# A change to a kernel

A Trainium2 kernel in raw Bass for eight cores. Each change is traced through the code before it is run; then its result is given, and at the end why.

## The inputs

From the reference program:

~~~python
D_MODEL = 1024
BATCH = 8
SEQ = 2048
DEPTH = 1
DEC_BATCH = 128
DEC_SEQ = 1
PAST_LEN = 16384
PAGE_SIZE = 128
MIX_WIDTH = D_MODEL
POOL_WINDOWS = (2, 4, 8, 16)
POOL_GROUPS = len(POOL_WINDOWS)
POOL_WIDTH = MIX_WIDTH // 2
POOL_GC = POOL_WIDTH // POOL_GROUPS
POOL_HIST = max(POOL_WINDOWS) - 1
CONV_WIDTH = MIX_WIDTH - POOL_WIDTH
CONV_HEADS = 8
CONV_K = 3
IN_COLS = POOL_WIDTH + 3 * CONV_WIDTH
D_FF = 2816
PLE_DIM = 256
EPS = 1e-6
kernel_name = "hybrid_pool_shortconv_convffn_step"
def setup_inputs(seed: int = 0) -> dict:
    key = jax.random.key(seed)
    ks = iter(jax.random.split(key, 32))
    f32 = jnp.float32
    nrm = lambda shape, s=1.0: (jax.random.normal(next(ks), shape, f32) * s)
    gain = lambda shape: 1.0 + 0.05 * jax.random.normal(next(ks), shape, f32)
    return {
        "x_prompt": nrm((BATCH, SEQ, D_MODEL)),
        "x_sample": nrm((DEC_BATCH, DEC_SEQ, D_MODEL)),
        "state_pool": nrm((DEPTH, DEC_BATCH, POOL_HIST, POOL_WIDTH)),
        "state_conv": nrm((DEPTH, DEC_BATCH, CONV_K - 1, CONV_WIDTH)),
        "state_ffn": nrm((DEPTH, DEC_BATCH, CONV_K - 1, 2 * D_FF)),
        "p_prompt": nrm((DEPTH, BATCH, SEQ, PLE_DIM)),
        "p_sample": nrm((DEPTH, DEC_BATCH, DEC_SEQ, PLE_DIM)),
        "g_mix": gain((DEPTH, D_MODEL)),
        "w_in": nrm((DEPTH, D_MODEL, IN_COLS), D_MODEL ** -0.5),
        "w_pool": nrm((DEPTH, POOL_GROUPS, POOL_GC, POOL_GC), POOL_GC ** -0.5),
        "pool_scale": gain((DEPTH, POOL_WIDTH)),
        "conv_w": nrm((DEPTH, CONV_K, CONV_WIDTH), CONV_K ** -0.5),
        "conv_b": nrm((DEPTH, CONV_WIDTH), 0.02),
        "w_out": nrm((DEPTH, MIX_WIDTH, D_MODEL), MIX_WIDTH ** -0.5),
        "g_ffn": gain((DEPTH, D_MODEL)),
        "w_up": nrm((DEPTH, D_MODEL, 2 * D_FF), D_MODEL ** -0.5),
        "ffn_conv_w": nrm((DEPTH, CONV_K, 2 * D_FF), CONV_K ** -0.5),
        "ffn_conv_b": nrm((DEPTH, 2 * D_FF), 0.02),
        "w_down": nrm((DEPTH, D_FF, D_MODEL), D_FF ** -0.5),
        "g_ple": gain((DEPTH, D_MODEL)),
        "w_ple_gate": nrm((DEPTH, D_MODEL, D_MODEL), D_MODEL ** -0.5),
        "w_ple_proj": nrm((DEPTH, PLE_DIM, D_MODEL), PLE_DIM ** -0.5),
        "g_final": gain((D_MODEL,)),
    }
~~~

## The kernel

This version passes the check below. Parts that the changes do not touch are left out, as marked.

~~~python
import numpy as np
from contextlib import ExitStack
import concourse.bass as bass
import concourse.mybir as mybir
from concourse.bass_utils import run_bass_kernel_spmd
F32 = mybir.dt.float32
F32R = mybir.dt.float32r
AF = mybir.ActivationFunctionType
ALU = mybir.AluOpType
NCORES = 8
NPROMPT = 2048
NS = 16
BW = 416
BN = (416, 416, 416, 408, 408)
BO = (0, 416, 832, 1248, 1656)
NBLK = 5
LASTB = 4
NPR_LAST = BN[LASTB] - NS
TILES = ((0, 1, 2), (3, 4))
# ... lines 20 to 26 left out
ROWW = 432
NSCR = 9
# ... lines 29 to 31 left out
NRS = 5
EPS = 1e-6
GM, GF, GP, GFIN, PSC, CW, CB, FW, FB, NV = 0, 8, 16, 24, 32, 36, 48, 52, 184, 228
# ... lines 35 to 43 left out
    def tick(self, *name):
        self.n += 1
        assert name not in self.at, name
        self.at[name] = self.n
        return 1
# ... lines 49 to 56 left out
    def wait_ge(self, sem, count):
        if self.seen.get(sem.name, 0) < count:
            self.seen[sem.name] = count
            self.e.wait_ge(sem, count)
# ... lines 61 to 72 left out
def pair_of(subs, b):
    return next(S for S in subs if b in S)
def down_groups(t):
    return ((0, 1), (2, 3), (4, 5), (6, 7)) if t == 0 else ((0, 1, 2), (3, 4), (5, 6), (7,))
PROJ_AT = ({(1, 0): (((0, 1), 0),), (1, 1): (((0, 1), 1),), (2, 0): (((2,), 0),), (2, 1): (((2,), 1),),
# ... lines 78 to 85 stand in the diff
PROJ_ORDER = (0, 1, 2, 4, 5, 6, 3, 7)
X4S = (4, 5, 6, 7)
GSQ = (0, 1, 2, 3, 6, 7, 0, 1)
FOLDED = (("mix", 3), ("mix", 4), ("fin", 2))
PLACE = (0, 1, 2, 3, 4, 5, 1, 3)
# ... lines 91 to 96 left out
X_PIECE = {0: (0, 0, 1, 1, 2, 2, 3, 3), 1: (4, 4, 4, 4, 5, 5, 8, 8), 2: (6,) * 4 + (7,) * 4, 3: (11,) * 8, 4: (10,) * 8}
def sums_len(g):
    return 2 + g
def chained(kind, b):
    return kind in ("ffn", "ple") and b not in (2, LASTB)
def norm_plan():
# ... lines 103 to 109 stand in the diff
    return out
NORMS = norm_plan()
class Homes:
    def __init__(self):
        self.bank, self.bank_before = {}, {}
        self.scr, self.scr_before = {}, {}
        self.root, self.root_before = {}, {}
# ... lines 117 to 121 left out
    def take_banks(self, n, *name):
        for i in list(self.cool):
            self.cool[i] -= n
            if self.cool[i] <= 0:
                del self.cool[i]
        p = self.next["ps"]
        for _ in range(16):
            if n == 2 and p % 2:
                p = (p + 1) % 8
            if not any((p + i) in self.held or (p + i) in self.cool for i in range(n)):
                break
            p = (p + 1) % 8
        else:
            raise AssertionError("banks")
        self.next["ps"] = (p + n) % 8
        self.bank[name] = p
        self.bank_before[name] = tuple(self.had.get(("ps", p + i)) for i in range(n))
        for i in range(n):
            self.had["ps", p + i] = name
        return p
    def hold_stat(self, *name):
        for c in (7, 6, 5, 4):
            if c not in self.held:
                self.held.add(c)
                self.bank[("st",) + name] = c
                self.bank_before[("st",) + name] = (self.had.get(("ps", c)),)
                self.had["ps", c] = ("st",) + name
                return
        raise AssertionError("stat banks")
    def rest_stat(self, *name):
        c = self.bank[("st",) + name]
        self.held.discard(c)
        self.cool[c] = 5
    def ring(self, what, n):
        s = self.next[what]
        for _ in range(n):
# ... lines 158 to 162 left out
    def take_scr(self, *name, keep=False):
        s = self.ring("scr", NSCR)
        self.scr[name] = s
        self.scr_before[name] = self.had.get(("scr", s))
        self.had["scr", s] = name
        if keep:
            self.kept["scr"].add(s)
# ... lines 170 to 172 left out
    def take_root(self, *name):
        s = self.ring("rs", NRS)
        self.root[name] = s
        self.root_before[name] = self.had.get(("rs", s))
        self.had["rs", s] = name
        self.kept["rs"].add(s)
    def give_root(self, *name):
        self.kept["rs"].discard(self.root[name])
    def walk(self):
# ... lines 182 to 189 stand in the diff
            for pi in range(3):
                for n, (j, S) in enumerate(up_order(t, pi)):
                    for q in range(2):
                        self.take_banks(len(S), "up", q, j, S)
                        if pi == 0 and n == 0 and q == 0:
                            self.rest_stat("ffn", TILES[t][-1])
                        self.take_scr("up", q, j, S)
# ... lines 197 to 214 left out
            for bi, b in enumerate(TILES[t]):
                self.hold_stat("ple", b)
                if t == 0 and bi == 1:
                    self.hold_stat("mix", 4)
                self.walk_proj(t, "pd", b)
            for bi, b in enumerate(TILES[t]):
                self.walk_gate(t, bi, b)
# ... lines 222 to 239 stand in the diff
                        pass
    def sums(self, S, g):
        self.take_scr("sum0", S, g, keep=True)
        self.take_scr("sum1", S, g, keep=True)
        yield
        for _ in range(g):
# ... lines 246 to 284 left out
        for _ in more:
# ... lines 286 to 288 left out
        bi = blks.index(b)
# ... lines 290 to 328 left out
def build_pass(found):
    nc = bass.Bass("TRN2", target_bir_lowering=False, dynamic_dma_scratch_size=2048)
    homes = Homes()
    PE, ACT, DVE, POOL = (Tally(found and found[i]) for i in range(4))
# ... lines 333 to 364 left out
    with es:
        def sb(name, shape, dt=F32):
            return es.enter_context(nc.sbuf_tensor(name, shape, dt))
# ... lines 368 to 370 left out
        SCR = sb("SCR", [128, NSCR, 2, ROWW])
        WS = sb("WS", [128, NW, WCOL], F32R)
        RS = sb("RS", [128, NRS, BW])
# ... lines 374 to 376 left out
        EPSV = sb("EPSV", [128, 1])
# ... lines 378 to 387 left out
        PS = es.enter_context(nc.psum_tensor("PS", [128, 8, 512], F32))
        def sem(name):
            return es.enter_context(nc.semaphore(name))
        pe_done, act_done, dve_done, pool_done = (sem(n + "_done") for n in ("pe", "act", "dve", "pool"))
        vec_landed, wp_landed, state_landed, side_out = (
            sem(n) for n in ("vec_landed", "wp_landed", "state_landed", "side_out"))
        x_landed = [sem("x_landed%d" % i) for i in range(12)]
# ... lines 395 to 398 left out
        RAW = R[:, RSLOT[3], :, :].rearrange("p k c -> p (k c)")
        U2 = RAW[:, 0:4 * ROWW].rearrange("p (g c) -> p g c", g=4)
        X4 = SCR[:, 4:8, :, :].rearrange("p s b c -> p (s b) c")
        def vcol(c):
            return VEC[:, c:c + 1]
        def r_at(b, k):
            return R[:, RSLOT[b], k, 0:BN[b]]
        def r_wide(S, k):
            return R[:, RSLOT[S[0]]:RSLOT[S[0]] + len(S), k, 0:BN[S[0]]]
        def h_at(b, k, halo=0):
            return H[:, k, HBASE[b] - halo:HBASE[b] + BN[b]]
        def g_at(b, k):
            o = GSLOT[b] * BW
            return GB[:, k, o:o + BN[b]]
# ... lines 413 to 415 left out
        def scr(i, S, a=0, z=None):
            z = BN[S[0]] if z is None else z
            return SCR[:, i, 0:len(S), 16 + a:16 + z]
        def psv(bank, S, a=0, z=None):
            z = BN[S[0]] if z is None else z
            return PS[:, bank:bank + len(S), a:z]
        def row(S, g, a, z, bi=0, nb=1):
            if S == (2,):
                return U2[:, g:g + 1, 16 + a:16 + z]
            return SCR[:, homes.scr["row", S, g], bi:bi + nb, 16 + a:16 + z]
        def sq_at(kind, b, k):
            if (kind, b) in FOLDED:
                return place_at(kind, b, PLACE[k])
            if kind == "fin":
                o = GSLOT[b] * BW
                return GB[:, GSQ[k], o:o + BN[b]]
            return h_at(b, k)
# ... lines 433 to 442 left out
        def root_at(kind, b):
            if (kind, b) in homes.root:
                return RS[:, homes.root[kind, b], 0:BN[b]]
            return PS[:, homes.bank["st", kind, b], 0:BN[b]]
        def stat_at(kind, b):
            return PS[:, homes.bank["st", kind, b], 0:BN[b]]
        def terms(kind, b):
            if (kind, b) in FOLDED:
                return [("sum", add) for add in last_adds(kind, b)]
            pairs = NORMS[kind, b][0]
# ... lines 453 to 460 left out
        def pe_program(e):
            w = Lane(e)
            ones_taken = {}
            def unit(t, u):
                i = t * NUNIT + u
                w.wait_ge(w_landed[i % NW], 16 * (i // NW + 1))
                return i
# ... lines 468 to 479 left out
            def side_by_side(groups, b, nk, rhs, ready, halo=0, order=None, after=None, late=0):
                order = order or tuple(range(nk))
                early, half = groups[:len(groups) - late], nk // 2
                steps = [(i, early) for i in range(half)] + [(i, groups[-late:]) for i in range(half if late else 0)]
                for i, now in steps + [(i, groups) for i in range(half, nk)]:
                    k = order[i]
                    for name, S, u in now:
                        lhs = w_at(u, nk)
                        for bi, c in enumerate(S):
                            if i == 0:
                                bank_free(name, bi)
                            ready(c, k)
                            ins = e.matmul(PS[:, homes.bank[name] + bi, 0:BN[c] + halo], lhs[:, k, :], rhs(c, k),
                                           start=i == 0, stop=i == nk - 1)
                        if i == nk - 1:
                            ins.then_inc(pe_done, PE.tick(*name))
                            PE.also("unit", u)
                    if after and i in after:
                        after[i]()
            def group(name, S, u, nk, rhs, ready, halo=0, mid=None):
                lhs = w_at(u, nk)
                for bi, c in enumerate(S):
                    bank_free(name, bi)
                    for k in range(nk):
                        ready(c, k)
                        ins = e.matmul(PS[:, homes.bank[name] + bi, 0:BN[c] + halo], lhs[:, k, :], rhs(c, k),
                                       start=k == 0, stop=k == nk - 1)
                        if bi == len(S) - 1 and k == nk - 1:
                            ins.then_inc(pe_done, PE.tick(*name))
                            PE.also("unit", u)
                    if bi == 0 and mid:
                        mid()
            def ones(kind, b, n=8):
                todo = terms(kind, b)
                i = ones_taken.get((kind, b), 0)
                for what, m in todo[i:i + n]:
# ... lines 516 to 528 left out
                    else:
                        w.wait_ge(act_done, ACT("sq", kind, b, m))
                    rhs = place_at(kind, b, m[0]) if what == "sum" else sq_at(kind, b, 2 * m if what == "pair" else m)
                    e.matmul(stat_at(kind, b), ONES[:, :], rhs, start=i == 0,
                             stop=i == len(todo) - 1).then_inc(pe_done, PE.tick("one", kind, b, i))
                    i += 1
                    if i == len(todo):
                        PE.also("stat", kind, b)
                ones_taken[kind, b] = i
            def h_rhs(halo):
                return lambda c, k: h_at(c, k, halo)
            def h_ready(kind, halo=None):
                def ready(c, k):
                    if halo and c in (0, 3):
# ... lines 543 to 560 stand in the diff
                for bi, c in enumerate(S):
                    bank_free(name, bi)
                    w.wait_ge(dve_done, DVE("sum_end", S, g))
# ... lines 564 to 570 stand in the diff
                        group(("cg", j, S), S, unit(t, u), 8, h_rhs(2), ready, halo=2)
                        group(("hv", j, S), S, unit(t, u + 1), 8, h_rhs(2), ready, halo=2)
                        for S_, g in PROJ_AT[t].get((j, si), ()):
                            pool_projection(S_, g)
                        group(("bg", j, S), S, unit(t, u + 2), 8, h_rhs(0), ready)
            def closing(t, b):
                def ready_sums():
                    ones("ffn", b)
# ... lines 579 to 581 left out
            def out_stage(t):
                def ready(c, k):
# ... lines 584 to 598 left out
            def up_stage(t, pi):
                ready = h_ready("ffn", (None, "hsf")[t])
# ... lines 601 to 606 left out
            def g_ready(t, pi):
                def ready(c, k):
# ... lines 609 to 611 left out
            def down_stage(t, pi):
                ready = g_ready(t, pi)
                nk = PARTS[pi][1] - PARTS[pi][0]
                for gi, ocs in enumerate(down_groups(t)):
                    for S in SUBS[t]:
                        if gi == 0:
                            side_by_side([(("dn", pi, oc, S), S, unit(t, DN0[pi] + oc)) for oc in ocs], S, nk, g_at,
                                         ready, late=(0, 1)[t])
# ... lines 620 to 624 left out
            def last_down_stage(t):
                ready = g_ready(t, 2)
                blks = TILES[t]
                for bi, b in enumerate(blks):
                    side_by_side([(("pd", b, oc), (b,), unit(t, DN0[2] + oc)) for oc in range(4)], b, 8, g_at, ready,
                                 after={3: lambda: ones("ple", blks[bi - 1])} if bi else None)
# ... lines 631 to 635 left out
            def gate_stage(t):
                ready = h_ready("ple")
                blks = TILES[t]
                for bi, b in enumerate(blks):
                    for oc in range(8):
# ... lines 641 to 650 left out
                        w.wait_ge(act_done, ACT("half", b))
                        for k in range(2):
                            ins = e.matmul(PS[:, homes.bank["gp", b, oc], 0:BN[b]], wp[:, k, c0:c0 + 128],
                                           g_at(b, 4 + k), start=k == 0, stop=k == 1)
                        ins.then_inc(pe_done, PE.tick("gp", b, oc))
                        PE.also("unit", i)
                        if b not in (2, LASTB) and oc in (5, 7):
                            ones("fin", b, 1)
                        elif b == LASTB and oc >= 3:
                            ones("fin", b, 2 if oc == 7 else 1)
                        if bi and oc == (2, 1)[t]:
# ... lines 662 to 668 stand in the diff
                    up_stage(t, pi)
                    if pi < 2:
                        down_stage(t, pi)
                last_down_stage(t)
                gate_stage(t)
            ones("fin", LASTB)
        def act_program(e):
            w = Lane(e)
            def scr_free(*name):
                old = homes.scr_before[name]
                if old is None:
                    return
                if old[0] in ("row", "sum0", "sum1"):
                    w.wait_ge(dve_done, DVE("sum_end", *old[1:]))
                    if old[0] == "row" and LASTB in old[1]:
                        w.wait_ge(pool_done, POOL("uout", old[2]))
                elif old[0] == "cg":
                    w.wait_ge(dve_done, DVE("tap", *old[1:]))
                    if LASTB in old[2]:
                        w.wait_ge(pool_done, POOL("cout", old[1]))
                elif old[0] == "cv":
                    w.wait_ge(dve_done, DVE("bg", *old[1:]))
                elif old[0] == "up":
                    w.wait_ge(pool_done, POOL("g", *old[2:]))
                elif old[0] == "gt":
                    w.wait_ge(pool_done, POOL("r", *old[1:]))
                elif old[0] == "x4":
                    w.wait_ge(dve_done, DVE("ap", "mix", 4, 2 * (old[1] - 4) + 1))
            def square(kind, b, k):
                if k in NORMS[kind, b][1]:
                    return
                if kind == "mix":
                    w.wait_ge(x_landed[X_PIECE[b][k]], 16)
                elif kind == "ffn":
                    w.wait_ge(dve_done, DVE("po", b, k))
                elif kind == "ple":
                    w.wait_ge(dve_done, DVE("pd", b, k))
                elif (b, k) == (LASTB, 7):
                    w.wait_ge(dve_done, DVE("r", b, k))
                else:
                    w.wait_ge(pool_done, POOL("r", b, k))
                if k >= 6 and (kind, b) in FOLDED:
                    if kind == "fin":
                        w.wait_ge(dve_done, DVE("pair", kind, b, k - 6))
                    else:
                        w.wait_ge(pool_done, POOL("add", kind, b, *DVE_ADDS[k - 6]))
                elif k >= 6 and kind == "fin":
                    if b != LASTB and k == 7:
                        w.wait_ge(dve_done, DVE("pair", kind, b, 0))
                    else:
                        w.wait_ge(pe_done, PE("one", kind, b, k - 6))
                e.activation(out=sq_at(kind, b, k), in_=norm_in(kind, b, k),
                             func=AF.Square).then_inc(act_done, ACT.tick("sq", kind, b, k))
            def close(kind, b, func=AF.Ln):
                w.wait_ge(pe_done, PE("stat", kind, b))
                e.activation(out=root_at(kind, b), in_=stat_at(kind, b), func=func, bias=EPSV[:, 0:1],
                             scale=1.0 / 1024.0).then_inc(act_done, ACT.tick("close", kind, b))
                if func == AF.Ln:
                    root(kind, b)
            def close_copied(kind, b):
                w.wait_ge(act_done, ACT("close", kind, b))
                e.activation(out=root_at(kind, b), in_=root_at(kind, b),
                             func=AF.Ln).then_inc(act_done, ACT.tick("log", kind, b))
                w.wait_ge(act_done, ACT("log", kind, b))
                root(kind, b)
            def root(kind, b):
                w.wait_ge(act_done, ACT("close", kind, b))
                e.activation(out=root_at(kind, b), in_=root_at(kind, b), func=AF.Exp,
                             scale=-0.5).then_inc(act_done, ACT.tick("root", kind, b))
# ... lines 738 to 766 stand in the diff
            def pool_projection(S, g):
                w.wait_ge(pe_done, PE("pm", S, g))
                w.wait_ge(vec_landed, 16)
                e.activation(out=g_wide(S, g), in_=psv(homes.bank["pm", S, g], S), func=AF.Identity,
                             scale=vcol(PSC + g)).then_inc(act_done, ACT.tick("pm", S, g))
            def conv_stage(t):
                for j in range(4):
                    for si, S in enumerate(conv_subs(t, j)):
# ... lines 775 to 777 left out
                        w.wait_ge(pe_done, PE("cg", j, S))
                        e.activation(out=scr(CG, S, -2), in_=psv(homes.bank["cg", j, S], S, 0, n + 2),
                                     func=AF.Copy).then_inc(act_done, ACT.tick("cg", j, S))
# ... lines 781 to 783 left out
                        e.activation(out=scr(CV, S), in_=scr(CG, S), func=AF.Identity, scale=vcol(CW + 8 + j),
                                     bias=vcol(CB + j)).then_inc(act_done, ACT.tick("cv", j, S))
# ... lines 786 to 798 left out
            def up_stage(t, pi):
                if pi == 0:
                    close("ffn", TILES[t][-1])
                for j, S in up_order(t, pi):
                    n = BN[S[0]]
                    for q in range(2):
                        c = j + 22 * q
                        bk, A = homes.bank["up", q, j, S], homes.scr["up", q, j, S]
# ... lines 807 to 811 left out
                        e.activation(out=scr(A, S), in_=psv(bk, S, 2, n + 2), func=AF.Identity,
                                     scale=vcol(FW + 88 + c),
                                     bias=vcol(FB + c)).then_inc(act_done, ACT.tick("up", q, j, S))
                    A = homes.scr["up", 0, j, S]
# ... lines 816 to 835 left out
            def gate_stage(t):
                blks = TILES[t]
                for bi, b in enumerate(blks):
                    for oc in range(8):
# ... lines 840 to 845 left out
                        e.activation(out=scr(homes.scr["gt", b, oc], (b,)), in_=psv(homes.bank["gt", b, oc], (b,)),
                                     func=AF.Tanh, scale=0.5).then_inc(act_done, ACT.tick("gt", b, oc))
# ... lines 848 to 853 left out
                        if bi and oc == 0:
                            square("fin", blks[bi - 1], 7)
                        if bi and t == 0 and oc == 2:
                            close("fin", blks[bi - 1], AF.Identity)
                        if bi and t == 1 and oc == 1:
                            close("fin", blks[bi - 1])
# ... lines 860 to 870 stand in the diff
                    up_stage(t, pi)
                    if t == 0 and pi == 1:
                        for k in range(8):
                            square("mix", 3, k)
                        close("mix", 3)
                last_down_stage(t)
                gate_stage(t)
            close("fin", LASTB)
        def dve_program(e):
            w = Lane(e)
            def scr_free(*name):
                old = homes.scr_before[name]
                if old is None:
                    return
                if old[0] in ("row", "sum0", "sum1"):
                    w.wait_ge(dve_done, DVE("sum_end", *old[1:]))
                    if old[0] == "row" and LASTB in old[1]:
                        w.wait_ge(pool_done, POOL("uout", old[2]))
                elif old[0] == "cg":
                    w.wait_ge(dve_done, DVE("tap", *old[1:]))
                    if LASTB in old[2]:
                        w.wait_ge(pool_done, POOL("cout", old[1]))
                elif old[0] == "cv":
                    w.wait_ge(dve_done, DVE("bg", *old[1:]))
                elif old[0] == "up":
                    w.wait_ge(pool_done, POOL("g", *old[2:]))
                elif old[0] == "gt":
                    w.wait_ge(pool_done, POOL("r", *old[1:]))
                elif old[0] == "x4":
                    w.wait_ge(dve_done, DVE("ap", "mix", 4, 2 * (old[1] - 4) + 1))
            def square(kind, b, k):
                w.wait_ge(x_landed[X_PIECE[b][k]], 16)
                x = norm_in(kind, b, k)
                e.tensor_tensor(out=sq_at(kind, b, k), in0=x, in1=x,
                                op=ALU.mult).then_inc(dve_done, DVE.tick("sq", kind, b, k))
            def apply(kind, b, k):
                w.wait_ge(vec_landed, 16)
                w.wait_ge(act_done, ACT("root", kind, b))
                if kind == "mix" and b > 2:
                    w.wait_ge(pe_done, PE("gt", b - 3, 7))
                gain = {"mix": GM, "ffn": GF, "ple": GP, "fin": GFIN}[kind]
                e.scalar_tensor_tensor(out=r_at(b, k) if kind == "fin" else h_at(b, k), in0=norm_in(kind, b, k),
                                       scalar=vcol(gain + k), in1=root_at(kind, b), op0=ALU.mult,
                                       op1=ALU.mult).then_inc(dve_done, DVE.tick("ap", kind, b, k))
            def applies(kind, b, ks):
                for k in ks:
                    apply(kind, b, k)
            def pool_sums(S, g):
# ... lines 919 to 925 stand in the diff
                                op=ALU.add).then_inc(dve_done, DVE.tick("sum", S, g, 0))
                yield
                for i in range(g):
                    sh, lo = 2 << i, 4 << i
# ... lines 930 to 932 left out
                    e.tensor_tensor(out=SCR[:, dst, 0:nb, lo:16 + n], in0=SCR[:, cur, 0:nb, lo:16 + n],
                                    in1=SCR[:, cur, 0:nb, lo - sh:16 + n - sh],
                                    op=ALU.add).then_inc(dve_done, DVE.tick("sum", S, g, i + 1))
# ... lines 936 to 942 left out
                if S[0] == 0:
                    w.wait_ge(pool_done, POOL("invc", g))
                    e.tensor_tensor(out=SCR[:, dst, 0, 0:15], in0=SCR[:, cur, 0, 16:31], in1=INVC[:, g, 0:15],
                                    op=ALU.mult).then_inc(dve_done, DVE.tick("head", g))
# ... lines 947 to 949 left out
                if LASTB in S:
                    us = row(S, g, NPR_LAST, n, S.index(LASTB))[:, 0, :]
                    w.wait_ge(dve_done, DVE("pools", g))
                    e.tensor_tensor(out=SCR[:, dst, 0, 0:NS], in0=us, in1=POOLS[:, g, :],
                                    op=ALU.add).then_inc(dve_done, DVE.tick("sample", g))
                    w.wait_ge(dve_done, DVE("sample", g))
                    e.scalar_tensor_tensor(out=g_at(LASTB, g)[:, NPR_LAST:n], in0=SCR[:, dst, 0, 0:NS], scalar=1.0 / wdw,
                                           in1=us, op0=ALU.mult,
# ... lines 958 to 970 stand in the diff
                                pass
            def beside_conv(t):
                if t == 1:
                    for k in range(8):
                        apply("fin", 0, k)
                        yield
                    yield
# ... lines 978 to 987 stand in the diff
                        next(beside, None)
                for j in range(4):
                    for S in conv_subs(t, j):
                        n = BN[S[0]]
                        nf = FILL_LAST if t == 1 and j == 3 else FILL[t]
                        CG, CV = homes.scr["cg", j, S], homes.scr["cv", j, S]
                        w.wait_ge(act_done, ACT("cg", j, S))
                        w.wait_ge(pe_done, PE("hv", j, S))
                        e.tensor_tensor(out=scr(CG, S, -2), in0=psv(homes.bank["hv", j, S], S, 0, n + 2),
                                        in1=scr(CG, S, -2), op=ALU.mult).then_inc(dve_done, DVE.tick("hv", j, S))
                        some(nf[0])
                        w.wait_ge(act_done, ACT("cv", j, S))
# ... lines 1000 to 1038 left out
            def up_stage(t, pi):
                for i, (j, S) in enumerate(up_order(t, pi)):
                    n = BN[S[0]]
                    first = pi == 0 and i == 0
                    for q in range(2):
                        c = j + 22 * q
                        bk, A = homes.bank["up", q, j, S], homes.scr["up", q, j, S]
# ... lines 1046 to 1065 left out
            def state_bases():
                def bc(c, n):
                    return VEC[:, c:c + n].unsqueeze(2).to_broadcast([128, n, NS])
                s0 = RAW[:, 544:1248].rearrange("p (c s) -> p c s", s=NS)
# ... lines 1070 to 1096 left out
            def down_stage(t, pi):
                for gi, ocs in enumerate(down_groups(t)):
                    for S in SUBS[t]:
                        for oc in ocs:
# ... lines 1101 to 1103 left out
                            bk = homes.bank["dn", pi, oc, S]
# ... lines 1105 to 1110 left out
            def gate_stage(t):
                blks = TILES[t]
                for bi, b in enumerate(blks):
# ... lines 1114 to 1128 left out
                    for oc in range(8):
# ... lines 1130 to 1137 left out
                        if (b, oc) == (LASTB, 7):
                            w.wait_ge(dve_done, DVE("gp", b, oc))
                            e.tensor_tensor(out=r_at(b, oc), in0=SCR[:, T, 0, 16:16 + BN[b]], in1=r_at(b, oc),
                                            op=ALU.add).then_inc(dve_done, DVE.tick("r", b, oc))
                        if b != LASTB and oc in (3, 5, 7):
                            m = oc // 2 - 1
                            w.wait_ge(act_done, ACT("sq", "fin", b, 2 * m + 1))
                            e.tensor_tensor(out=sq_at("fin", b, 2 * m), in0=sq_at("fin", b, 2 * m),
                                            in1=sq_at("fin", b, 2 * m + 1),
                                            op=ALU.add).then_inc(dve_done, DVE.tick("pair", "fin", b, m))
                        if oc in ends:
# ... lines 1149 to 1159 stand in the diff
                    up_stage(t, pi)
                    if pi < 2:
                        down_stage(t, pi)
                proj_stage(t, "pd", "ple")
                gate_stage(t)
            applies("fin", LASTB, range(8))
        def pool_program(e):
            w = Lane(e)
            sent = [0]
            def weights(n):
                for _ in range(n):
                    i = sent[0]
                    if i == NUNIT * len(TILES):
                        return
                    if i >= NW:
                        w.wait_ge(pe_done, PE("unit", i - NW))
                    u, slot = i % NUNIT, i % NW
                    cols = unit_cols[u] * 128
                    e.dma_start(out=WS[:, slot, 0:cols], in_=wst_d[u, :, 0:cols]).then_inc(w_landed[slot], 16)
                    sent[0] += 1
# ... lines 1180 to 1190 left out
            def conv_stage(t):
# ... lines 1192 to 1194 left out
                def some(n):
                    for _ in range(n):
                        if skip[0]:
                            skip[0] -= 1
                            continue
                        g = next(sums, None)
                        if g is None:
                            return
                        left[g] -= 1
                        if left[g] == 0:
                            S = (LASTB,)
                            w.wait_ge(act_done, ACT("u", LASTB, g))
                            e.tensor_copy(out=UOUT[:, g, :], in_=row(S, g, NPR_LAST - 15, BN[LASTB])[:, 0, :]
                                          ).then_inc(pool_done, POOL.tick("uout", g))
# ... lines 1209 to 1248 left out
            def up_stage(t, pi):
                order = up_order(t, pi)
                for i, (j, S) in enumerate(order):
                    A, V = homes.scr["up", 0, j, S], homes.scr["up", 1, j, S]
# ... lines 1253 to 1258 left out
                    if t == 0 and pi == 0 and i == 5:
                        w.wait_ge(dve_done, DVE("ap", "ffn", 2, 7))
                        e.tensor_copy(out=HSF[:, :, :], in_=H[:, :, 848 + BW - 2:848 + BW].bitcast(F32)
                                      ).then_inc(pool_done, POOL.tick("hsf_kept"))
            def gate_stage(t):
                blks = TILES[t]
                for bi, b in enumerate(blks):
                    for oc in range(8):
                        if (b, oc) != (LASTB, 7):
                            w.wait_ge(dve_done, DVE("gp", b, oc))
                            e.tensor_tensor(out=r_at(b, oc), in0=SCR[:, homes.scr["gt", b, oc], 0, 16:16 + BN[b]],
                                            in1=r_at(b, oc), op=ALU.add).then_inc(pool_done, POOL.tick("r", b, oc))
                        if t == 0 and bi == 1 and oc == 0:
                            w.wait_ge(pe_done, PE("gt", 0, 7))
                            w.wait_ge(pool_done, POOL("hsm_kept"))
# ... lines 1274 to 1293 stand in the diff
                    w.wait_ge(dve_done, DVE("ap", "mix", 2, 7))
                    e.tensor_copy(out=HSM[:, :, :], in_=H[:, :, 848 + BW - 16:848 + BW].bitcast(F32)
                                  ).then_inc(pool_done, POOL.tick("hsm_kept"))
                conv_stage(t)
                if t == 1:
                    w.wait_ge(pool_done, POOL("hsf_kept"))
                    w.wait_ge(pe_done, PE("bg", 3, (4,)))
                    e.tensor_copy(out=H[:, :, HBASE[3] - 2:HBASE[3]], in_=HSF[:, :, :]
                                  ).then_inc(pool_done, POOL.tick("hsf"))
# ... lines 1303 to 1312 left out
        def sp_program(e):
# ... lines 1314 to 1334 left out
            for s in X4S:
                _, q, j, S = homes.scr_before["x4", s]
# ... lines 1337 to 1360 left out
        with nc.Block() as block:
            @block.tensor
            def _(e):
                pe_program(e)
            @block.scalar
            def _(e):
                act_program(e)
            @block.vector
            def _(e):
                dve_program(e)
            @block.gpsimd
            def _(e):
                pool_program(e)
            @block.sync
            def _(e):
# ... lines 1376 to 1482 left out
~~~

## The check

Each version is built for the chip and then run in the instruction-level simulator with its race detector on. The run must end, and the outputs must be finite and agree with the reference within bounds. A version can fail by a data race, a semaphore race, a deadlock, NaN or inf, wrong values, a read of memory that it has not written, or a refusal by the build. The simulator fills memory that was never written with NaN and refuses most reads of bytes that still belong to an earlier tile.

## Change 1, to the kernel above

~~~diff
--- before.py
+++ after.py
@@ -78,8 +78,8 @@
             (3, 0): (((0, 1), 2),), (3, 1): (((0, 1), 3),)},
            {(0, 0): (((3,), 0), ((3,), 1)), (1, 0): (((3,), 2),), (2, 0): (((3,), 3),)})
 PROJ_LEFT = ((((2,), 2), ((2,), 3)), tuple(((4,), g) for g in range(4)))
-SUMS_FIRST = (((0, 1), 0), ((0, 1), 1))
-SUMS = ((((2,), 0), ((0, 1), 2), ((2,), 1), ((0, 1), 3), ((2,), 2), ((2,), 3)),
+SUMS_FIRST = (((0, 1), 0),)
+SUMS = ((((0, 1), 1), ((2,), 0), ((0, 1), 2), ((2,), 1), ((0, 1), 3), ((2,), 2), ((2,), 3)),
         tuple(((4,), g) for g in range(4)))
 FILL = {0: (1, 0, 2), 1: (2, 0, 5)}
 FILL_LAST = (1, 0, 1)
@@ -103,7 +103,7 @@
     out = {}
     for b in range(NBLK):
         last = b in (2, 4)
-        out["mix", b] = (0, {0: (1, 3, 5, 7), 1: (5, 7)}.get(b, ()))
+        out["mix", b] = (4 if b in (1, 2) else 0, (1, 3, 5, 7) if b == 0 else ())
         out["ffn", b] = (3, ())
         out["ple", b] = (2 if last else 3, ())
         out["fin", b] = (0 if b == LASTB else 3, ())
@@ -182,8 +182,14 @@
         self.hold_stat("mix", 0)
         self.rest_stat("mix", 0)
         for t in range(2):
-            self.walk_u(t)
+            if t == 0:
+                self.walk_u_weighed()
+            else:
+                self.walk_u(t)
             self.walk_conv(t)
+            if t == 0:
+                for b in TILES[0]:
+                    self.give_root("rows", b)
             for b in TILES[t]:
                 self.hold_stat("ffn", b)
                 self.walk_proj(t, "po", b)
@@ -222,18 +228,23 @@
             if t == 0:
                 self.kept["scr"].difference_update(X4S)
                 self.give_root("mix", 4)
+    def walk_u_weighed(self):
+        for g in range(4):
+            self.take_scr("row", (0, 1), g, keep=True)
+        for b in TILES[0]:
+            if b:
+                self.hold_stat("mix", b)
+            for g in range(4):
+                self.take_banks(1, "u", b, g)
+            self.take_root("rows", b)
+        self.rest_stat("mix", 1)
+        self.rest_stat("mix", 2)
     def walk_u(self, t):
         for bi, b in enumerate(TILES[t]):
-            if t == 0 and bi == 0 or t == 1:
-                S = (0, 1) if t == 0 else (b,)
-                for g in range(4):
-                    self.take_scr("row", S, g, keep=True)
-            if t == 0 and b < 2:
-                self.hold_stat("mix", b + 1)
+            for g in range(4):
+                self.take_scr("row", (b,), g, keep=True)
             for g in range(4):
                 self.take_banks(1, "u", b, g)
-            if t == 0 and b < 2:
-                self.rest_stat("mix", b + 1)
             if b == 3:
                 for g in range(4):
                     for _ in self.sums((3,), g):
@@ -543,18 +554,28 @@
                         w.wait_ge(pool_done, POOL(halo))
                     w.wait_ge(dve_done, DVE("ap", kind, c, k))
                 return ready
+            def weighed_ready(c, k):
+                if c == 0 and k in (4, 6):
+                    w.wait_ge(act_done, ACT("weighed", c, k))
+                else:
+                    w.wait_ge(dve_done, DVE("weighed", c, k))
+            def u_weighed_stage():
+                us = [unit(0, 0)]
+                for g in range(4):
+                    if g:
+                        us.append(unit(0, g))
+                    group(("u", 0, g), (0,), us[g], 8, g_at, weighed_ready)
+                side_by_side([(("u", 1, g), (1,), us[g]) for g in range(4)], 1, 8, g_at, weighed_ready)
+                side_by_side([(("u", 2, g), (2,), us[g]) for g in (0, 1)], 2, 8, g_at, weighed_ready,
+                             after={3: lambda: ones("mix", 1)})
+                side_by_side([(("u", 2, g), (2,), us[g]) for g in (2, 3)], 2, 8, g_at, weighed_ready,
+                             after={7: lambda: ones("mix", 2)})
             def u_stage(t):
-                ready = h_ready("mix", ("halo", "hsm")[t])
+                ready = h_ready("mix", "hsm")
                 for b in TILES[t]:
-                    def some(gs, after=None):
+                    for gs in ((0, 1), (2, 3)):
                         us = [unit(t, g) for g in gs]
-                        side_by_side([(("u", b, g), (b,), u) for g, u in zip(gs, us)], b, 8, h_rhs(16), ready,
-                                     halo=16, after=after)
-                    if b == 1:
-                        some(range(4), {3: lambda: ones("mix", 2, 4), 4: lambda: ones("mix", 2, 4)})
-                    else:
-                        some((0, 1))
-                        some((2, 3), {3: lambda: ones("mix", 1, 4), 7: lambda: ones("mix", 1, 4)} if b == 0 else None)
+                        side_by_side([(("u", b, g), (b,), u) for g, u in zip(gs, us)], b, 8, h_rhs(16), ready, halo=16)
             def pool_projection(S, g):
                 name = ("pm", S, g)
                 w.wait_ge(wp_landed, 16)
@@ -564,7 +585,7 @@
                     ins = e.matmul(PS[:, homes.bank[name] + bi, 0:BN[c]], WP[:, g, :], g_at(c, g), start=True, stop=True)
                 ins.then_inc(pe_done, PE.tick(*name))
             def conv_stage(t):
-                ready = h_ready("mix")
+                ready = h_ready("mix", ("halo", None)[t])
                 for j in range(4):
                     for si, S in enumerate(conv_subs(t, j)):
                         u = 4 + 3 * j
@@ -662,7 +683,10 @@
                             ones("fin", blks[bi - 1])
             ones("mix", 0)
             for t in range(2):
-                u_stage(t)
+                if t == 0:
+                    u_weighed_stage()
+                else:
+                    u_stage(t)
                 conv_stage(t)
                 out_stage(t)
                 for pi in range(3):
@@ -738,29 +762,48 @@
             def load_ln(col):
                 e.activation(out=DUMMY[:, col:col + 1], in_=EPSV[:, 0:1],
                              func=AF.Ln).then_inc(act_done, ACT.tick("table", ACT.n))
-            def rows(t, b, gs):
-                S, bi = ((0, 1), b) if b < 2 else ((b,), 0)
+            def rows(b, gs):
+                S, bi, halo = ((0, 1), b, 0) if b < 2 else ((b,), 0, 0 if b == 2 else 16)
                 for g in gs:
                     w.wait_ge(pe_done, PE("u", b, g))
-                    if bi == 0 and b != 2:
+                    if b > 2:
                         scr_free("row", S, g)
                     bk = homes.bank["u", b, g]
-                    e.activation(out=row(S, g, -16, BN[b], bi), in_=PS[:, bk:bk + 1, 0:16 + BN[b]],
+                    e.activation(out=row(S, g, -halo, BN[b], bi), in_=PS[:, bk:bk + 1, 0:halo + BN[b]],
                                  func=AF.Copy).then_inc(act_done, ACT.tick("u", b, g))
+            def weighed(b, ks):
+                w.wait_ge(vec_landed, 16)
+                for k in ks:
+                    w.wait_ge(x_landed[X_PIECE[b][k]], 16)
+                    e.activation(out=g_at(b, k), in_=r_at(b, k), func=AF.Identity,
+                                 scale=vcol(GM + k)).then_inc(act_done, ACT.tick("weighed", b, k))
+            def squares(b, ks):
+                for k in ks:
+                    square("mix", b, k)
+            def close_twice(b):
+                w.wait_ge(pe_done, PE("stat", "mix", b))
+                e.activation(out=root_at("rows", b), in_=stat_at("mix", b), func=AF.Ln, bias=EPSV[:, 0:1],
+                             scale=1.0 / 1024.0).then_inc(act_done, ACT.tick("close", "mix", b))
+                w.wait_ge(act_done, ACT("close", "mix", b))
+                for name, out in (("mix", stat_at("mix", b)), ("rows", root_at("rows", b))):
+                    e.activation(out=out, in_=root_at("rows", b), func=AF.Exp,
+                                 scale=-0.5).then_inc(act_done, ACT.tick("root", name, b))
+            def u_weighed_stage():
+                squares(0, (0, 2, 4, 6))
+                weighed(0, (4, 6))
+                close_twice(0)
+                rows(0, range(4))
+                squares(1, range(8))
+                squares(2, range(4))
+                close_twice(1)
+                rows(1, range(4))
+                squares(2, range(4, 8))
+                rows(2, (0, 1))
+                close_twice(2)
+                rows(2, (2, 3))
             def u_stage(t):
                 for b in TILES[t]:
-                    if b == 1:
-                        for k in range(8):
-                            square("mix", 2, k)
-                        close("mix", 2)
-                        rows(t, b, range(4))
-                        continue
-                    rows(t, b, (0, 1))
-                    if b == 0:
-                        for k in range(8):
-                            square("mix", 1, k)
-                        close("mix", 1)
-                    rows(t, b, (2, 3))
+                    rows(b, range(4))
                     if b == 3:
                         close_copied("fin", 0)
                         close_copied("fin", 1)
@@ -860,11 +903,10 @@
                 square("fin", blks[-1], 7)
             w.wait_ge(dve_done, DVE("eps"))
             load_ln(0)
-            for k in range(8):
-                square("mix", 0, k)
-            close("mix", 0)
+            u_weighed_stage()
             for t in range(2):
-                u_stage(t)
+                if t:
+                    u_stage(t)
                 conv_stage(t)
                 out_stage(t)
                 for pi in range(3):
@@ -919,7 +961,11 @@
                 n, nb, wdw = BN[S[0]], len(S), POOL_W[g]
                 cur, dst = homes.scr["sum0", S, g], homes.scr["sum1", S, g]
                 for b in S:
-                    w.wait_ge(act_done, ACT("u", b, g))
+                    if b < 3:
+                        w.wait_ge(pool_done, POOL("row", b, g))
+                        w.wait_ge(pool_done, POOL("history", b))
+                    else:
+                        w.wait_ge(act_done, ACT("u", b, g))
                 scr_free("sum0", S, g)
                 e.tensor_tensor(out=SCR[:, cur, 0:nb, 2:16 + n], in0=row(S, g, -14, n, 0, nb),
                                 in1=row(S, g, -15, n - 1, 0, nb),
@@ -958,13 +1004,30 @@
                                            op1=ALU.subtract).then_inc(dve_done, DVE.tick("sample_mean", g))
                 DVE.also("sum_end", S, g)
                 yield
+            def weighed(b, ks):
+                w.wait_ge(vec_landed, 16)
+                for k in ks:
+                    w.wait_ge(x_landed[X_PIECE[b][k]], 16)
+                    e.tensor_scalar(out=g_at(b, k), in0=r_at(b, k), scalar1=vcol(GM + k), scalar2=None,
+                                    op0=ALU.mult).then_inc(dve_done, DVE.tick("weighed", b, k))
+            def squares(b, ks):
+                for k in ks:
+                    square("mix", b, k)
+            def u_weighed_stage():
+                squares(0, (1, 3))
+                weighed(0, (0, 1, 2, 3))
+                squares(0, (5, 7))
+                weighed(0, (5, 7))
+                applies("mix", 0, range(8))
+                weighed(1, range(8))
+                weighed(2, range(8))
+                applies("mix", 1, range(8))
+                for S, g in SUMS_FIRST:
+                    for _ in pool_sums(S, g):
+                        pass
+                applies("mix", 2, range(8))
             def u_stage(t):
                 for b in TILES[t]:
-                    if b == 0:
-                        square("mix", 1, 5)
-                        square("mix", 1, 7)
-                    if t == 0 and b < 2:
-                        applies("mix", b + 1, range(8))
                     if b == 3:
                         for g in range(4):
                             for _ in pool_sums((3,), g):
@@ -978,10 +1041,6 @@
                 for S, g in SUMS[t]:
                     yield from pool_sums(S, g)
             def conv_stage(t):
-                if t == 0:
-                    for S, g in SUMS_FIRST:
-                        for _ in pool_sums(S, g):
-                            pass
                 beside = beside_conv(t)
                 def some(n):
                     for _ in range(n):
@@ -1149,11 +1208,10 @@
                             applies(*what, ends[oc])
             e.memset(ONES[:, :].bitcast(F32), 1.0).then_inc(dve_done, DVE.tick("ones"))
             e.memset(EPSV[:, :], EPS).then_inc(dve_done, DVE.tick("eps"))
-            for k in (1, 3, 5, 7):
-                square("mix", 0, k)
-            applies("mix", 0, range(8))
+            u_weighed_stage()
             for t in range(2):
-                u_stage(t)
+                if t:
+                    u_stage(t)
                 conv_stage(t)
                 proj_stage(t, "po", "ffn")
                 for pi in range(3):
@@ -1274,20 +1332,51 @@
                             e.tensor_copy(out=H[:, :, 8:24], in_=HSM[:, :, :]).then_inc(pool_done, POOL.tick("hsm"))
                         if bi == len(blks) - 1:
                             weights((1, 1, 0, 3)[oc % 4])
+            def rows(b, gs):
+                S, bi = ((0, 1), b) if b < 2 else ((2,), 0)
+                r = homes.root["rows", b]
+                for g in gs:
+                    w.wait_ge(act_done, ACT("root", "rows", b))
+                    w.wait_ge(act_done, ACT("u", b, g))
+                    v = row(S, g, 0, BN[b], bi)
+                    e.tensor_tensor(out=v, in0=v, in1=RS[:, r:r + 1, 0:BN[b]],
+                                    op=ALU.mult).then_inc(pool_done, POOL.tick("row", b, g))
+            def pairs(b, ms):
+                for m in ms:
+                    w.wait_ge(act_done, ACT("sq", "mix", b, 2 * m + 1))
+                    e.tensor_tensor(out=sq_at("mix", b, 2 * m), in0=sq_at("mix", b, 2 * m),
+                                    in1=sq_at("mix", b, 2 * m + 1),
+                                    op=ALU.add).then_inc(pool_done, POOL.tick("pair", "mix", b, m))
+            def history(b, out, rows):
+                w.wait_ge(pool_done, POOL("row", b - 1, 3))
+                e.tensor_copy(out=out, in_=rows).then_inc(pool_done, POOL.tick("history", b))
             e.dma_start(out=VEC[:, :], in_=vec_d).then_inc(vec_landed, 16)
             w.wait_ge(x_landed[0], 16)
             weights(4)
             e.memset(H[:, :, 0:16].bitcast(F32), 0.0).then_inc(pool_done, POOL.tick("halo"))
+            s0 = homes.scr["row", (0, 1), 0]
+            assert all(homes.scr["row", (0, 1), g] == s0 + g for g in range(4))
+            e.memset(SCR[:, s0:s0 + 4, 0, 0:16], 0.0).then_inc(pool_done, POOL.tick("history", 0))
             for g, wdw in enumerate(POOL_W):
                 e.memset(INVC[:, g, :], 1.0 / wdw).then_inc(pool_done, POOL.tick("invc0", g))
                 w.wait_ge(pool_done, POOL("invc0", g))
                 for c in range(wdw - 1):
                     e.memset(INVC[:, g, c:c + 1], 1.0 / (c + 1)).then_inc(pool_done, POOL.tick("invc", g, c))
                 POOL.also("invc", g)
-            w.wait_ge(x_landed[7], 16)
-            weights(4)
+            rows(0, range(4))
+            pairs(1, range(4))
+            history(1, SCR[:, s0:s0 + 4, 1, 0:16], SCR[:, s0:s0 + 4, 0, BW:BW + 16])
+            w.wait_ge(x_landed[6], 16)
+            weights(3)
+            pairs(2, (0, 1))
+            rows(1, (0, 1))
+            pairs(2, (2, 3))
+            weights(1)
             e.dma_start(out=WP[:, :, :], in_=w_pool_d).then_inc(wp_landed, 16)
             weights(2)
+            rows(1, (2, 3))
+            history(2, U2[:, :, 0:16], SCR[:, s0:s0 + 4, 1, BW:BW + 16])
+            rows(2, range(4))
             for t in range(2):
                 weights(4)
                 if t == 0:
~~~

### Trace

1. The hunks in order.
   - `SUMS_FIRST` shrinks to `((0, 1), 0)`; `((0, 1), 1)` moves to the head of `SUMS[0]`.
   - `norm_plan`: mix blocks 1 and 2 get four pairs; no block but 0 has DVE squares.
   - `Homes`: `walk_u_weighed` takes four row slots, stat banks, `u` banks and three `RS` slots named `("rows", b)`, returned after `walk_conv`.
   - PE: `u` for blocks 0 to 2 reads `g_at`, without halo; `h_ready("mix", "halo")` moves to conv.
   - ACT: `weighed`, `close_twice`, and `rows` without halo for b < 3.
   - DVE: `weighed`, a new order of applies, the first sum before `applies("mix", 2, ...)`, and new waits in `pool_sums`.
   - Pool: in-place `rows` scaling, `pairs`, `history`, and a regrouped weight preload.

2. Algebra. `u` from x times gain, then multiplied by the per-column root, equals `u` from the normalised x, because the root is the same on every partition. `v` is `[128, 1, 416]` and `RS[:, r:r+1, 0:416]` matches. History for block 1 copies columns `BW:BW+16` = 416..431 of half 0, which are the last 16 data columns since data starts at 16. Block 2 copies the same columns of half 1 into `U2[:, :, 0:16]`. Both are `[128, 4, 16]`. The values are right.

3. Who writes `g_at` before PE reads? For block 0, ACT writes k = 4, 6 and DVE writes 0, 1, 2, 3, 5, 7; `weighed_ready` splits exactly so. Blocks 1 and 2 come wholly from DVE. Closed.

4. PSUM banks. `u` of block 0 takes 0..3. `hold_stat("mix", 1)` takes 7. Block 1 finds 4, 5, 6, skips held 7, then takes 0. `hold_stat("mix", 2)` finds 7 held and takes 6, last used by `("u", 1, 2)`. Block 2 takes 1, 2, 3, 4. Bank 6 is evacuated by `rows(1, ...)`, which ACT issues before `squares(2, range(4, 8))`. The last of those feeds Pool's `pairs(2, (2, 3))`; the bodies of `bank_free` and of the wait head of `ones` are left out. No printed line breaks here.

5. Does the new order deadlock? `close_twice(1)` needs `ones("mix", 1)`, placed after i = 3 of `u` (2, 0..1). That needs `weighed(2, ...)`, which DVE issues before `applies("mix", 1)`, and banks 1 and 2, freed by `rows(0, ...)`. It needs `pairs(1, ...)`, which Pool runs after `rows(0, ...)`. `u` (2, 3) uses bank 4, freed by `rows(1, ...)` after `close_twice(1)`, by which time PE has passed `ones("mix", 1)`. `ones("mix", 2)` needs `pairs(2, (2, 3))`, after `rows(1, (0, 1))`. `applies("mix", 2)` waits on a root that needs no sum. No cycle.

6. `close_twice`: Ln goes into `RS`, the wait on `ACT("close", ...)` follows, then the first Exp writes the stat bank and the second overwrites `RS` in place. The first only reads `RS`, on the same queue, before the second. DVE waits `ACT("root", "mix", b)` and Pool waits `ACT("root", "rows", b)`. The ScalarE queue is strict FIFO, as the Trainium skill's PSUM page states. The waits of DVE and Pool close their reads; the overwrite of `RS` by the second Exp has only queue order and no wait.

7. Square buffers in H. Pool pairs rewrite the even squares after `ACT("sq", ..., 2 * m + 1)`; applies rewrite H only after the root, which follows the stat, which follows the pairs. Whether `ones` waits for these pairs on `pool_done` is in left-out lines.

8. Fill counts. `SUMS[0]` now needs 3+2+4+3+5+4+5 = 26 steps against 8 × 3 = 24 from `FILL[0]`. Formerly it was 23. `((0, 1), 1)` needs 3 and PE wants it at (1, 1), with 9 steps already offered. `((0, 1), 3)` needs 17 at (3, 1), with 21 offered. Whether the last two steps are drained stands in left-out lines; nothing printed says they are lost.

9. Weights: 4 + 3 + 1 + 2 = 10 as before. Units 8 and 9 are sent before `rows(1, (2, 3))`; units from 10 on go after `rows(2, range(4))`.

10. Who still reads a row slot once its sum is done? `pool_sums((0, 1), 0)` waits for `POOL("row", b, 0)` and `POOL("history", b)` for b = 0 and 1. It does not wait for `("history", 2)`. Yet `history(2, U2[:, :, 0:16], SCR[:, s0:s0 + 4, 1, BW:BW + 16])` reads half 1 of all four slots, slot `s0` included. It is issued after `rows(1, (2, 3))`.

11. When is slot 0 written again? Rows hold 0..3 and the first sum holds 4 and 5. `scr_free` for an old `"row"` waits only `DVE("sum_end", *old[1:])`; its extra Pool wait, `uout`, applies only with `LASTB in old[1]`. That form implies a row slot is reusable per g after its own sum. The release line itself is left out. The ring then goes on at 6: `cg`, `cv` and the two buffers of `((0, 1), 1)` take 6, 7, 8 and 0 in some order. Slot 0 falls to the second sum buffer (DVE) or to `cv` (ACT). With S = (0, 1) either writes half 1 up to column 431, over the 416..431 that `history(2)` reads.

12. Does another path order that writer after `history(2)`?
   - `((0, 1), 1)` waits for `POOL("row", 1, 1)` and `("history", 1)`, both earlier in Pool's count.
   - `applies("mix", 2)` reaches back to `pairs(2, (2, 3))`, also earlier.
   - PE's units 4 to 9 were sent before `history(2)`; the first unit sent after it is 10, used at j = 2.
   - `invc` and `halo` are early.
   - The first wait for `("history", 2)` is in the sums of `(2,)`, which follow `((0, 1), 1)`.

   In time, Pool will probably have read already, but no semaphore says so. The suspicion stands.

13. Slots 1..3: their sums end no earlier than that of `((0, 1), 1)`. Row 1's slot could be retaken by ACT soon after, also before any wait for `("history", 2)`, though a write with S = (2,) touches only half 0. By the sum of `((0, 1), 2)`, DVE has waited for `("history", 2)`, so those are closed.

14. `RS` reuse: Pool's row reads precede the sums, the projections and the norms that take later slots, so they are ordered by data flow.

15. Weighing. Arithmetic, banks and progress hold on the printed lines. The fault found is the unprotected read by `history(2)` of a row slot that `sum_end` alone releases; the next write comes from ACT or DVE with no order against Pool. It rests on the left-out release of the row at its sum's end, which the printed `scr_free` cases support. The forecast is a data race in SBUF.

Verdict before the run: it fails with a data race (chance of passing: 27 in 100).

### Result

The version failed with a data race.

~~~text
RaceCondition: Single-core race (core 0)
WRITE(SCR) without proper synchronization with prior op READ(SCR) which is Pool instruction #66, but this WRITE is only synchronized with Pool instructions through #59.
Prior Instruction I-7712 :  PL TensorCopy out=[dt.float32@R_set:[[13312, 128], [432, 4], [1, 16]]] in=[dt.float32@SCR_set+848:[[7776, 128], [864, 4], [1, 16]]]  update:S[pool_done]++1
Current Instruction I-5000 : ACT Activation out=[dt.float32@SCR_set+16:[[7776, 128], [432, 2], [1, 416]]] in=[dt.float32@SCR_set+5200:[[7776, 128], [432, 2], [1, 416]], dt.float32@VEC_set+48:[[228, 128], [1, 1]], dt.float32@VEC_set+44:[[228, 128], [1, 1]], 0] func=ActivationFunctionType.Identity  update:S[act_done]++1
~~~

## Trying a fix

Steps 10 to 12 found it: SCR+848 is the read by `history(2)` of half 1, columns 416 to 431; SCR+16 is block 0's `cv` write (VEC+44, VEC+48: j = 0) into slot 0. Both `scr_free` functions must await `POOL("history", 2)` too, which also covers slots 1 to 3.

~~~diff
--- before.py
+++ after.py
@@ -705,4 +705,6 @@
                 if old[0] in ("row", "sum0", "sum1"):
                     w.wait_ge(dve_done, DVE("sum_end", *old[1:]))
+                    if old[0] == "row" and old[1] == (0, 1):
+                        w.wait_ge(pool_done, POOL("history", 2))
                     if old[0] == "row" and LASTB in old[1]:
                         w.wait_ge(pool_done, POOL("uout", old[2]))
@@ -927,4 +929,6 @@
                 if old[0] in ("row", "sum0", "sum1"):
                     w.wait_ge(dve_done, DVE("sum_end", *old[1:]))
+                    if old[0] == "row" and old[1] == (0, 1):
+                        w.wait_ge(pool_done, POOL("history", 2))
                     if old[0] == "row" and LASTB in old[1]:
                         w.wait_ge(pool_done, POOL("uout", old[2]))
~~~

Every ACT or DVE writer that replaces a `(0, 1)` row now waits for the last Pool read of the four slots. The copy needs the scaled rows of block 1 and earlier Pool work, all fed by ACT work before `conv_stage`, so no cycle appears. It is likely that the left-out `cv` lines call `scr_free`. The remaining risk is a hidden second fault in left-out releases, banks or the two extra sum steps. Chance of passing: 77 in 100.

The patched version passed the check.

The pass confirms the two waits against this race; the patched version was not run on a chip. They cure the fault and keep the change, giving up only reuse ahead of Pool's copy. "block 0's `cv` write" is wrong: its `[432,2]` pattern covers blocks 0 and 1. "must" is too strong: a wait on `POOL("history", 2)` in `pool_sums` for S = (0, 1), before `sum_end`, is another place, though untried. Neither hunk was tested alone. No printed line shows that `cv` calls `scr_free`, but only the two `scr_free` functions differ, so the pass implies that one of the new waits reaches that write.

## Why change 1 failed

The rule is the code's own: the write that reuses a ring slot must be ordered after every reader of the bytes that it overwrites, whichever engine reads. Before the change no Pool instruction read these rows, because ACT copied the halo from PSUM, so `sum_end` alone was enough. The Trainium skill's architecture overview calls unsynchronised concurrent access to the same memory a real hazard, so a chip could store overwritten history.

The trace in hindsight. The forecast was right. Steps 10 to 12 decided it, and they hold. Step 11 rested on the left-out release line and left open whether the writer was `cv` or a sum buffer; the message settles `cv`. Steps 4, 7 and 8 left doubts on left-out lines: the `bank_free` body, the waits in `ones`, and draining 26 sum steps with 24 offered. The patched version passed with those lines untouched, so none of them fails this check.

To carry over. When a change adds a new reader of a ring slot on another engine, here Pool copying history out of row slots, check that each next writer of the bytes it reads is ordered after that reader as well as after the old last user, by its own wait or through another wait that it depends on.
